# A change to a kernel

A Trainium2 kernel in raw Bass. Each change is traced through the code before it is run; then its result is given, and at the end why.

## The inputs

From the reference program:

~~~python
D_MODEL = 1024
BATCH = 1
SEQ = 256
DEPTH = 2
HEAD_DIM = 64
DIL_PATTERNS = ((128, 1), (512, 4), (2048, 16))
DIL_HEADS_PER_GROUP = 4
DIL_HEADS = len(DIL_PATTERNS) * DIL_HEADS_PER_GROUP
DIL_QBLOCK = 64
NA_HEADS = 8
GRID_W = 64
NA_ROWS_MAX = 8
NA_COLS = 16
NA_QCOLS = 16
D_FF = 2816
ROPE_THETA = 10000.0
RMS_EPS = 1e-6
NEG_INF = -1e30
DIL_QKV = 3 * DIL_HEADS * HEAD_DIM
NA_QKV = 3 * NA_HEADS * HEAD_DIM
IN_WIDTH = DIL_QKV + NA_QKV + 2 * D_MODEL
kernel_name = 'hybrid_dilated_neighbourhood_macaron'
_drawn_inputs = setup_inputs
def setup_inputs(seed: int = 0) -> dict:
    key = jax.random.key(seed)
    ks = jax.random.split(key, 14)
    f32 = jnp.float32
    def normal(k, shape, scale):
        return jax.random.normal(k, shape, f32) * scale
    def gain(k, shape):
        return 1.0 + 0.05 * jax.random.normal(k, shape, f32)
    return {
        'x': normal(ks[0], (BATCH, SEQ, D_MODEL), 1.0),
        'ffn1_norm': gain(ks[1], (DEPTH, D_MODEL)),
        'ffn1_w_up': normal(ks[2], (DEPTH, D_MODEL, 2 * D_FF), D_MODEL ** -0.5),
        'ffn1_w_down': normal(ks[3], (DEPTH, D_FF, D_MODEL), D_FF ** -0.5),
        'mix_norm': gain(ks[4], (DEPTH, D_MODEL)),
        'w_in': normal(ks[5], (DEPTH, D_MODEL, IN_WIDTH), D_MODEL ** -0.5),
        'na_rel_bias': normal(ks[6], (DEPTH, NA_HEADS, 2 * NA_ROWS_MAX - 1, 2 * NA_COLS - 1), 0.1),
        'w_branch_a': normal(ks[7], (DEPTH, DIL_HEADS_PER_GROUP * HEAD_DIM, D_MODEL), (DIL_HEADS_PER_GROUP * HEAD_DIM) ** -0.5),
        'w_branch_b': normal(ks[8], (DEPTH, NA_HEADS * HEAD_DIM, D_MODEL), (NA_HEADS * HEAD_DIM) ** -0.5),
        'w_out': normal(ks[9], (DEPTH, D_MODEL, D_MODEL), D_MODEL ** -0.5),
        'ffn2_norm': gain(ks[10], (DEPTH, D_MODEL)),
        'ffn2_w_up': normal(ks[11], (DEPTH, D_MODEL, 2 * D_FF), D_MODEL ** -0.5),
        'ffn2_w_down': normal(ks[12], (DEPTH, D_FF, D_MODEL), D_FF ** -0.5),
        'final_norm': gain(ks[13], (D_MODEL,)),
    }
def setup_inputs(seed=0):
    import zlib
    import numpy as np
    out = dict(_drawn_inputs(seed))
    spreads = {}
    factors = {'mix_norm': 3.63, 'na_rel_bias': 3.984}
    for name, (base, spread) in spreads.items():
        noise = np.random.default_rng([zlib.crc32(name.encode()), seed]).standard_normal(out[name].shape)
        drawn = base * np.exp(spread * noise) if base else spread * noise
        out[name] = jnp.asarray(drawn.astype(out[name].dtype))
    for name, factor in factors.items():
        out[name] = (out[name] * factor).astype(out[name].dtype)
    return out
~~~

## The kernel

This version passes the check below. Parts that the changes do not touch are left out, as marked.

~~~python
from contextlib import ExitStack
import concourse.bass as bass
import numpy as np
from concourse import mybir
ALU = mybir.AluOpType
ACT = mybir.ActivationFunctionType
F32 = mybir.dt.float32
F32R = mybir.dt.float32r
P = 128
SEQ = 256
TT = SEQ // P
D = 1024
KT = D // P
DEPTH = 2
D_FF = 2816
HD = 64
HALF = HD // 2
DIL_PATTERNS = ((128, 1), (512, 4), (2048, 16))
GROUPS = len(DIL_PATTERNS)
GROUP_HEADS = 4
DIL_HEADS = GROUPS * GROUP_HEADS
NA_HEADS = 8
HEADS = DIL_HEADS + NA_HEADS
GRID_W = 64
NA_COLS = 16
REL_ROWS, REL_COLS = 15, 31
DIL_W = DIL_HEADS * HD
NA_W = NA_HEADS * HD
NA_AT = 3 * DIL_W
GATE_AT = NA_AT + 3 * NA_W
IN_WIDTH = GATE_AT + 2 * D
EPS = 1e-6
NEG_INF = -1e30
NB = 512
UNIT = 2048
RING = 3
FC = 256
CHUNKS = D_FF // FC
F_UNITS = 3 * CHUNKS
M_UNITS = 30
L_UNITS = 2 * F_UNITS + M_UNITS
F1_AT, M_AT, F2_AT = 0, F_UNITS, F_UNITS + M_UNITS
assert F_UNITS % RING == 0 and M_UNITS % RING == 0
PHASES = 3
PAIRS = HEADS // 2
DIL_PAIRS = DIL_HEADS // 2
BIAS_ROWS = 6
V_AT, VC_AT, NQ_AT, G_AT, BA_AT, BB_AT, O_AT = 6, 8, 9, 15, 23, 24, 26
PROJ_CHUNKS = 12
QK_CHUNKS = (0, 1, 2, 5, 6)
Y_AT = 22
C_MASK = 0
C_NAMASK = C_MASK + GROUPS * TT * SEQ
C_COS = C_NAMASK + GRID_W
C_SIN = C_COS + TT * HALF
C_IDENT = C_SIN + TT * HALF
C_ALL = C_IDENT + P
def chunk_steps(i):
    if i < 4:
        return (2 * i, 2 * i + 1)
    if i == 4:
        return (VC_AT,)
    return (NQ_AT + 2 * (i - 5), NQ_AT + 2 * (i - 5) + 1)
def step_chunk(m):
    for i in range(PROJ_CHUNKS):
        if m in chunk_steps(i):
            return i, chunk_steps(i).index(m)
    return None, 0
def pair_step(p):
    return NQ_AT + p if p < DIL_PAIRS else G_AT + 1 + p - DIL_PAIRS
def step_pair(m):
    for p in range(PAIRS):
        if pair_step(p) == m:
            return p
    return None
def build(nc, x_in, gains, w_up, w_down, w_in, rel_bias, w_a, w_b, w_out, consts, out):
    bias_rows = nc.dram_tensor("bias_rows", [DEPTH, P, NA_HEADS, BIAS_ROWS, GRID_W], F32, kind="Internal").ap()
    with ExitStack() as ctx:
        def sb(name, shape, dt=F32):
            return ctx.enter_context(nc.sbuf_tensor(name, shape, dt))
        def sem(name):
            return ctx.enter_context(nc.semaphore(name))
# ... lines 83 to 89 left out
        qT = sb("qT", [P, PAIRS, SEQ])
        kT = sb("kT", [P, PAIRS, SEQ])
# ... lines 92 to 95 left out
        cst = sb("cst", [P, C_ALL])
        hT_hi = sb("hT_hi", [P, 2, SEQ], F32R)
        hT_lo = sb("hT_lo", [P, 2, SEQ], F32R)
# ... lines 99 to 129 left out
        ident = cst[:, C_IDENT:C_ALL]
        sum_sq, rstd, half_rstd, half_rstd2 = (stat[:, i, :] for i in range(4))
        minus_half, half, one_over_d, eps = (stat[:, i, :] for i in range(4, 8))
        bank = [ctx.enter_context(nc.psum_tensor(f"bank{i}", [P, NB], F32)) for i in range(8)]
        UP = (0, 1)
        TR = (2, 3)
        HT = 2
        ACC = ((4, 5), (6, 7))
        PROJ = ((0, 1), (4, 5))
        SC = (6, 7)
        PT, OB = 2, 3
        YT = (6, 7, 2)
        BANK_A = ((0, 1), (6, 7))
        BANK_B = ((4, 2), (5, 3))
        MT = (0, 1)
        x_loaded = sem("x_loaded")
        consts_loaded = sem("consts_loaded")
        gain_loaded = sem("gain_loaded")
        bias_spread = sem("bias_spread")
# ... lines 149 to 153 left out
        split_free = sem("split_free")
        x_updated = sem("x_updated")
# ... lines 156 to 158 left out
        xT_lo = sem("xT_lo")
# ... lines 160 to 166 left out
        hidden_done = sem("hidden_done")
        hT_done = sem("hT_done")
        hT_hi_done = sem("hT_hi_done")
        hT_lo_done = sem("hT_lo_done")
        acc_done = sem("acc_done")
        proj_done = sem("proj_done")
# ... lines 173 to 177 left out
        qkT_done = sem("qkT_done")
        qkT_read = sem("qkT_read")
# ... lines 180 to 209 left out
        HALF_MAJOR = ((0, 0), (1, 0), (0, 1), (1, 1))
        def unit_used(eng, l, at, u, c=None):
            n = l * L_UNITS + at + u + 1 + RING
            eng.wait_ge(split_free, n if c is None else n + c * 3)
# ... lines 214 to 220 left out
            def load_gain(row):
                sp.dma_start(gain[:, :], gains[row, :].partition_broadcast(P)).then_inc(gain_loaded, 16)
# ... lines 223 to 267 left out
            def feed_forward(f, l, at, next_gain):
                n0 = l * L_UNITS + at
                unit(n0, 0, up_unit(f, l, 0, 0))
                unit(n0 + 1, 1, up_unit(f, l, 0, 1))
                with sp.Fori(1, CHUNKS) as c:
                    unit(n0 + c * 3 - 1, 2, up_unit(f, l, c, 0))
                    unit(n0 + c * 3, 0, up_unit(f, l, c, 1))
                    unit(n0 + c * 3 + 1, 1, down_unit(f, l, c - 1))
                load_gain(next_gain)
                unit(n0 + F_UNITS - 1, 2, down_unit(f, l, CHUNKS - 1))
# ... lines 278 to 313 left out
        def _(pool):
            for tile, number in ((minus_half, -0.5), (half, 0.5), (one_over_d, 1.0 / D), (eps, EPS)):
                pool.memset(tile, number).then_inc(numbers_set, 1)
            for l in range(DEPTH):
                for a in range(2):
                    for r in range(BIAS_ROWS):
                        at = l * NA_HEADS * REL_ROWS * REL_COLS + (r - 2 - a + 7) * REL_COLS + NA_COLS - 1
                        src = bass.AP(rel_bias.tensor, at, [[REL_ROWS * REL_COLS, NA_HEADS], [-1, GRID_W], [1, GRID_W]])
                        dst = bias_rows[l, GRID_W * a:GRID_W * (a + 1), :, r, :].rearrange("q h k -> h q k")
                        pool.dma_start(dst, src).then_inc(bias_spread, 16)
            def norm_factors(ph):
                pool.wait_ge(squares_done, ph * TT + TT)
                pool.tensor_tensor(rstd, sum_sq, one_over_d, ALU.mult).then_inc(pool_chain, 1)
                pool.wait_ge(pool_chain, ph * 4 + 1)
                pool.tensor_tensor(rstd, rstd, eps, ALU.add).then_inc(pool_chain, 1)
                pool.wait_ge(pool_chain, ph * 4 + 2)
                pool.tensor_tensor(rstd, rstd, minus_half, ALU.pow).then_inc(pool_chain, 1)
                pool.wait_ge(pool_chain, ph * 4 + 3)
                pool.tensor_tensor(half_rstd, rstd, half, ALU.mult).then_inc(pool_chain, 1)
                pool.wait_ge(pool_chain, ph * 4 + 4)
                pool.tensor_tensor(half_rstd2, rstd, half_rstd, ALU.mult).then_inc(rstd_ready, 1)
            def rope(l, i):
                heads = qk_raw[:, :, :].rearrange("p t (h s d) -> p t h s d", h=8, s=2)
                turned = qk_rot.rearrange("p t (h s d) -> p t h s d", h=8, s=2)
                c = cos.unsqueeze(2).to_broadcast([P, TT, 8, HALF])
                s = sin.unsqueeze(2).to_broadcast([P, TT, 8, HALF])
                pool.wait_ge(proj_read, l * 16 + 2 * i + 2)
                if i >= 1:
                    pool.wait_ge(qkT_done, l * 5 + i)
                pool.tensor_tensor(rope_tmp[:, 2], heads[:, :, :, 1, :], c, ALU.mult).then_inc(rope_pool_part, 1)
                pool.tensor_tensor(rope_tmp[:, 3], heads[:, :, :, 0, :], s, ALU.mult).then_inc(rope_pool_part, 1)
                pool.wait_ge(rope_pool_part, l * 6 + 2 * i + 2)
                pool.tensor_tensor(turned[:, :, :, 1, :], rope_tmp[:, 2], rope_tmp[:, 3], ALU.add).then_inc(rope_pool, 1)
            pool.wait_ge(numbers_set, 4)
            pool.wait_ge(consts_loaded, 16)
            with pool.Fori(0, DEPTH) as l:
                norm_factors(l * PHASES)
                pool.wait_ge(bias_loaded, l * 16 + 16)
                rows = bias[:, :, :, :].rearrange("p h r k -> p (h r) k")
                pool.tensor_tensor(rows, rows, na_mask.unsqueeze(1).to_broadcast([P, NA_HEADS * BIAS_ROWS, GRID_W]),
                                   ALU.add).then_inc(bias_ready, 1)
                norm_factors(l * PHASES + 1)
                for i in range(GROUPS):
                    rope(l, i)
                pool.wait_ge(mix_ready, l + 1)
                pool.wait_ge(o_read, l * PAIRS + DIL_PAIRS)
                oh = o_dil[:, :, :, :].rearrange("p h t d -> p (h t) d")
                wts = mix_d[:, :, :].rearrange("p g j -> p (g j)").unsqueeze(2).to_broadcast([P, DIL_HEADS * TT, HD])
                pool.tensor_tensor(oh, oh, wts, ALU.mult).then_inc(mix_part, 1)
                pool.wait_ge(mix_part, l * 2 + 1)
                og = [o_dil[:, g * GROUP_HEADS:(g + 1) * GROUP_HEADS, :, :] for g in range(GROUPS)]
                pool.tensor_tensor(og[0], og[0], og[1], ALU.add).then_inc(mix_part, 1)
                pool.wait_ge(mix_part, l * 2 + 2)
                ya = y[:, :, 0:GROUP_HEADS * HD].rearrange("p t (h d) -> p h t d", h=GROUP_HEADS)
                pool.tensor_tensor(ya, og[0], og[2], ALU.add).then_inc(y_dil_done, 1)
                norm_factors(l * PHASES + 2)
            norm_factors(DEPTH * PHASES)
        @block.scalar
        def _(act):
            act.dma_start(x[:, :, :], x_in.rearrange("(t p) n -> p t n", p=P)).then_inc(x_loaded, 16)
            act.dma_start(cst[:, :], consts).then_inc(consts_loaded, 16)
            def hi(l, at, u, c=None):
                slot = (at + u) % RING
                n = l * L_UNITS + at + u
                turn = l * (L_UNITS // RING) + (at + u) // RING + 1
                if c is not None:
                    n = n + c * 3
                    turn = turn + c
                act.wait_ge(raw_arrived[slot], turn * 32)
                act.wait_ge(split_free, n + 1)
                act.activation(w_hi[slot][:, :], raw[slot][:, :], ACT.Copy).then_inc(hi_done, 1)
            def transposed_hi(ph):
                for g, (t, n) in enumerate(GROUP4):
                    act.wait_ge(xT_done, ph * 4 + g + 1)
                    act.activation(a_hi[:, 4 * n:4 * n + 4, t * P:(t + 1) * P],
                                   bank[TR[g % 2]][:, :].rearrange("p (k s) -> p k s", k=4), ACT.Copy).then_inc(xT_hi, 1)
            def sum_squares(ph):
                for t in range(TT):
                    act.activation(squares, x[:, t, :], ACT.Square, accum_out=sum_sq[:, t:t + 1]).then_inc(squares_done, 1)
                    if t == 0:
                        act.wait_ge(squares_done, ph * TT + 1)
            def feed_forward(l, f, at, prefetch):
                ph = l * PHASES + 2 * f
                ff = l * 2 + f
                transposed_hi(ph)
                act.wait_ge(xg_ready, ph * 4 + 4)
                sum_squares(ph)
                hi(l, at, 2)
                def tanh(c):
                    for t in range(TT):
                        if t == 0:
                            act.wait_ge(up_done, ff * CHUNKS + c + 1)
                        else:
                            unit_used(act, l, at, *((1, None) if isinstance(c, int) and c == 0 else (0, c)))
                        act.activation(tanh_g[:, t, :], bank[UP[t]][:, 0:FC], ACT.Tanh,
                                       scale=half_rstd[:, t:t + 1]).then_inc(tanh_done, 1)
                def hT_upper(c):
                    act.wait_ge(hT_done, ff * CHUNKS + c + 1)
                    act.activation(hT_hi[:, :, :], bank[HT][:, :].rearrange("p (k s) -> p k s", k=2),
                                   ACT.Copy).then_inc(hT_hi_done, 1)
                act.wait_ge(rstd_ready, ph + 1)
                tanh(0)
                with act.Fori(1, CHUNKS) as c:
                    hi(l, at, 0, c)
                    hi(l, at, 1, c)
                    hT_upper(c - 1)
                    hi(l, at, 2, c)
                    tanh(c)
                if prefetch:
                    hi(l, at, F_UNITS)
                hT_upper(CHUNKS - 1)
                if prefetch:
                    hi(l, at, F_UNITS + 1)
            def mixer(l):
                ph = l * PHASES + 1
                transposed_hi(ph)
                act.wait_ge(xg_ready, ph * 4 + 4)
                sum_squares(ph)
                for m in range(M_UNITS):
                    hi(l, M_AT, m + 2)
                    if m == 1:
                        act.wait_ge(rstd_ready, ph + 1)
                    for j, i in enumerate(QK_CHUNKS):
                        if m == chunk_steps(i)[-1] + 2:
                            act.wait_ge(qkT_done, l * 5 + j + 1)
                            for s in range(2):
                                ft = bank[PROJ[i % 2][s]][:, :].rearrange("p (f s) -> p f s", f=2)
                                if i < GROUPS:
                                    dst = (qT, kT)[s][:, 2 * i:2 * i + 2, :]
                                else:
                                    at = DIL_PAIRS + 2 * s
                                    dst = (qT, kT)[i - 5][:, at:at + 2, :]
                                is_q = (i < GROUPS and s == 0) or i == 5
                                act.activation(dst, ft, ACT.Copy, scale=HD ** -0.5 if is_q else 1.0).then_inc(qkT_read, 1)
                    i, _ = step_chunk(m - 1)
                    if i is not None and chunk_steps(i)[-1] == m - 1:
                        if 1 <= i < GROUPS or i == 5:
                            act.wait_ge(rope_dve, l * GROUPS + min(i, GROUPS))
                            act.wait_ge(rope_pool, l * GROUPS + min(i, GROUPS))
                        if i == 6:
                            act.wait_ge(qkT_done, l * 5 + 4)
# ... lines 455 to 479 left out
                                e = act.activation(probs[:, hh, t, :], probs[:, hh, t, :], ACT.Exp,
                                                   bias=neg_top[:, h, t:t + 1], accum_out=den[:, h, t:t + 1])
                            e.then_inc(exp_done, 1)
                    if m == pair_step(DIL_PAIRS - 1) + 1:
                        act.wait_ge(mix_exp_in, l + 1)
                        act.activation(mix_e[:, :, :], mix_d[:, :, :], ACT.Exp).then_inc(mix_exp, 1)
                    if m == Y_AT:
# ... lines 487 to 490 left out
                    if m == O_AT - 1:
                        for g, (t, n) in enumerate(HALF_MAJOR):
                            act.wait_ge(mT_done, l * 4 + g + 1)
                            act.activation(a_hi[:, 4 * n:4 * n + 4, t * P:(t + 1) * P],
                                           bank[MT[g % 2]][:, :].rearrange("p (k s) -> p k s", k=4),
                                           ACT.Copy).then_inc(mT_hi, 1)
            act.wait_ge(x_loaded, 16)
            with act.Fori(0, DEPTH) as l:
                hi(l, F1_AT, 0)
                hi(l, F1_AT, 1)
                feed_forward(l, 0, F1_AT, True)
                mixer(l)
                feed_forward(l, 1, F2_AT, False)
            act.wait_ge(x_updated, DEPTH * 12)
            sum_squares(DEPTH * PHASES)
        @block.vector
        def _(dve):
            for i in range(2 * RING):
                dve.memset(credits[:, i:i + 1], 0.0).then_inc((lo_done, split_free)[i % 2], 1)
            def lo(l, at, u, c=None):
                slot = (at + u) % RING
                n = l * L_UNITS + at + u
                if c is not None:
                    n = n + c * 3
                dve.wait_ge(hi_done, n + 1)
                dve.tensor_tensor(w_lo[slot][:, :], raw[slot][:, :], w_hi[slot][:, :].bitcast(F32),
                                  ALU.subtract).then_inc(lo_done, 1)
            def update(l, ph, end, g):
                t, n = GROUP4[g]
                k = (ph - 1) * 4 + g + 1
                if g < 3:
                    dve.wait_ge(acc_done, (ph - 1) * 3 + g + 1)
                else:
                    unit_used(dve, l, end, -1)
                part = x[:, t, n * NB:(n + 1) * NB]
                dve.scalar_tensor_tensor(part, bank[ACC[t][n]][:, :], 0.5, part, ALU.mult, ALU.add).then_inc(x_updated, 1)
                return k
# ... lines 528 to 533 left out
            def transposed_lo(ph, g):
                t, n = GROUP4[g]
                dve.wait_ge(xT_hi, ph * 4 + g + 1)
                dve.tensor_tensor(a_lo[:, 4 * n:4 * n + 4, t * P:(t + 1) * P],
                                  bank[TR[g % 2]][:, :].rearrange("p (k s) -> p k s", k=4),
                                  a_hi[:, 4 * n:4 * n + 4, t * P:(t + 1) * P].bitcast(F32),
                                  ALU.subtract).then_inc(xT_lo, 1)
            def phase_input(l, ph, at, with_update):
                dve.wait_ge(gain_loaded, ph * 16 + 16)
                for g in range(4):
                    k = update(l, ph, at, g) if with_update else None
                    scaled(ph, g, k)
                    if g >= 1:
                        transposed_lo(ph, g - 1)
                transposed_lo(ph, 3)
            def feed_forward(l, f, at, prefetch, with_update):
                ph = l * PHASES + 2 * f
                ff = l * 2 + f
                phase_input(l, ph, at, with_update)
                lo(l, at, 2)
                dve.wait_ge(rstd_ready, ph + 1)
                def hide(c):
                    for t in range(TT):
                        k = ff * 2 * CHUNKS + c * 2 + t + 1
                        dve.wait_ge(tanh_done, k)
                        dve.scalar_tensor_tensor(gated[:, t, :], tanh_g[:, t, :], 1.0, bank[UP[t]][:, 0:FC],
                                                 ALU.add, ALU.mult).then_inc(gated_done, 1)
                        dve.wait_ge(gated_done, k)
                        dve.scalar_tensor_tensor(hidden[:, t, :], gated[:, t, :], half_rstd2[:, t:t + 1],
                                                 bank[UP[t]][:, FC:2 * FC], ALU.mult, ALU.mult).then_inc(hidden_done, 1)
                def hT_lower(c):
                    dve.wait_ge(hT_hi_done, ff * CHUNKS + c + 1)
                    dve.tensor_tensor(hT_lo[:, :, :], bank[HT][:, :].rearrange("p (k s) -> p k s", k=2),
                                      hT_hi[:, :, :].bitcast(F32), ALU.subtract).then_inc(hT_lo_done, 1)
                hide(0)
                with dve.Fori(1, CHUNKS) as c:
                    lo(l, at, 0, c)
                    lo(l, at, 1, c)
                    hT_lower(c - 1)
                    lo(l, at, 2, c)
                    hide(c)
                if prefetch:
                    lo(l, at, F_UNITS)
                hT_lower(CHUNKS - 1)
                if prefetch:
                    lo(l, at, F_UNITS + 1)
            def rope(l, i):
                heads = qk_raw[:, :, :].rearrange("p t (h s d) -> p t h s d", h=8, s=2)
                turned = qk_rot.rearrange("p t (h s d) -> p t h s d", h=8, s=2)
# ... lines 583 to 650 left out
            def mixer(l):
                ph = l * PHASES + 1
                phase_input(l, ph, M_AT, True)
                for m in range(M_UNITS):
                    p = step_pair(m)
                    before = step_pair(m - 1)
                    for hh in range(2):
                        if before is not None:
                            probs_turned(l, 2 * before + hh)
                        if p is not None:
                            if p == DIL_PAIRS and hh == 0:
                                dve.wait_ge(bias_ready, l + 1)
                            masked(l, 2 * p + hh)
                    lo(l, M_AT, m + 2)
                    if m in (2, 4, 6):
                        rope(l, m // 2 - 1)
                    if before is not None:
                        products_read(l, before)
                    if before == DIL_PAIRS - 1:
                        mix_weights(l)
                    if m == Y_AT:
                        for j in range(3):
                            dve.wait_ge(yT_hi_done, l * 3 + j + 1)
                            dve.tensor_tensor(yT_lo[:, 2 * j:2 * j + 2, :],
                                              bank[YT[j]][:, :].rearrange("p (f s) -> p f s", f=2),
                                              yT_hi[:, 2 * j:2 * j + 2, :].bitcast(F32), ALU.subtract).then_inc(yT_lo_done, 1)
                    if m == BA_AT:
                        dve.wait_ge(gates_done, l * 8 + 8)
                        for g, (t, n) in enumerate(GROUP4):
                            if g < 3:
                                dve.wait_ge(a_done, l * 3 + g + 1)
                            else:
                                unit_used(dve, l, M_AT, BA_AT)
                            dve.scalar_tensor_tensor(merged[:, t, n * NB:(n + 1) * NB], gates[:, t, n * NB:(n + 1) * NB], 1.0,
                                                     bank[BANK_A[t][n]][:, :], ALU.add, ALU.mult).then_inc(a_read, 1)
                    if m == O_AT - 1:
                        dve.wait_ge(a_read, l * 4 + 4)
                        for g, (t, n) in enumerate(HALF_MAJOR):
                            if g < 3:
                                dve.wait_ge(b_done, l * 3 + g + 1)
                            else:
                                unit_used(dve, l, M_AT, O_AT - 1)
                            if g >= 1:
                                dve.wait_ge(merged_done, l * 4 + g)
                            dve.scalar_tensor_tensor(from_b, gates[:, t, D + n * NB:D + (n + 1) * NB], 1.0,
                                                     bank[BANK_B[t][n]][:, :], ALU.add, ALU.mult).then_inc(b_read, 1)
                            dve.wait_ge(b_read, l * 4 + g + 1)
                            part = merged[:, t, n * NB:(n + 1) * NB]
                            dve.tensor_tensor(part, part, from_b, ALU.add).then_inc(merged_done, 1)
                            if g >= 1:
                                merged_lo(l, g - 1)
                        merged_lo(l, 3)
            def merged_lo(l, g):
                t, n = HALF_MAJOR[g]
                dve.wait_ge(mT_hi, l * 4 + g + 1)
                dve.tensor_tensor(a_lo[:, 4 * n:4 * n + 4, t * P:(t + 1) * P],
                                  bank[MT[g % 2]][:, :].rearrange("p (k s) -> p k s", k=4),
                                  a_hi[:, 4 * n:4 * n + 4, t * P:(t + 1) * P].bitcast(F32),
                                  ALU.subtract).then_inc(mT_lo, 1)
            dve.wait_ge(x_loaded, 16)
            dve.wait_ge(consts_loaded, 16)
            with dve.Fori(0, DEPTH) as l:
                lo(l, F1_AT, 0)
                lo(l, F1_AT, 1)
                feed_forward(l, 0, F1_AT, True, False)
                mixer(l)
                feed_forward(l, 1, F2_AT, False, True)
                for g in range(4):
                    update(l, l * PHASES + 3, L_UNITS, g)
                dve.wait_ge(x_updated, l * 12 + 12)
            dve.wait_ge(gain_loaded, (DEPTH * PHASES + 1) * 16)
            dve.wait_ge(rstd_ready, DEPTH * PHASES + 1)
            for t in range(TT):
                dve.scalar_tensor_tensor(xg[:, t, :], x[:, t, :], rstd[:, t:t + 1], gain[:, :],
                                         ALU.mult, ALU.mult).then_inc(result_ready, 1)
        @block.tensor
        def _(pe):
# ... lines 728 to 731 left out
            def split_ready(l, at, u, c=None):
                n = l * L_UNITS + at + u
                if c is not None:
                    n = n + c * 3
                pe.wait_ge(lo_done, n + 1 + RING)
            def cols(slot, t, a, dst, start, stop, js=range(4), nk=4):
                w = UNIT // nk
                for j in js:
                    k = nk * a + j
                    mm = product(dst[:, 0:w], a_hi[:, k, t * P:(t + 1) * P], a_lo[:, k, t * P:(t + 1) * P],
                                 w_hi[slot][:, j * w:(j + 1) * w], w_lo[slot][:, j * w:(j + 1) * w],
                                 start and j == 0, stop and j == nk - 1)
                return mm
            def rows(slot, s_hi, s_lo, k0, t, n, dst, start, stop):
                for j in range(2):
                    at = j * D + n * NB
                    mm = product(dst[:, :], s_hi[:, k0 + j, t * P:(t + 1) * P], s_lo[:, k0 + j, t * P:(t + 1) * P],
                                 w_hi[slot][:, at:at + NB], w_lo[slot][:, at:at + NB], start and j == 0, stop and j == 1)
                return mm
            def input_transposes(ph, gs):
                for g in gs:
                    t, n = GROUP4[g]
                    pe.wait_ge(xg_ready, ph * 4 + g + 1)
                    if g >= 2:
                        pe.wait_ge(xT_lo, ph * 4 + g - 1)
                    for j in range(4):
                        c = n * NB + j * P
                        tr = pe.transpose(bank[TR[g % 2]][:, j * P:(j + 1) * P], xg[:, t, c:c + P], ident)
                    tr.then_inc(xT_done, 1)
            def feed_forward(l, f, at):
                ph = l * PHASES + 2 * f
                ff = l * 2 + f
                def up(c, a, t, slot):
                    mm = cols(slot, t, a, bank[UP[t]], a == 0, a == 1)
                    if t == 1:
                        mm.then_inc(split_free, 1)
                    elif a == 1:
                        mm.then_inc(up_done, 1)
                def turn(c):
                    pe.wait_ge(hidden_done, ff * 2 * CHUNKS + c * 2 + 2)
                    for j in range(2):
                        for t in range(TT):
                            tr = pe.transpose(bank[HT][:, j * SEQ + t * P:j * SEQ + (t + 1) * P],
                                              hidden[:, t, j * P:(j + 1) * P], ident)
                    tr.then_inc(hT_done, 1)
                def down(c, slot, start, stop):
                    pe.wait_ge(hT_lo_done, ff * CHUNKS + c + 1)
                    for g, (t, n) in enumerate(GROUP4):
                        mm = rows(slot, hT_hi, hT_lo, 0, t, n, bank[ACC[t][n]], start, stop)
                        if g == 3:
                            mm.then_inc(split_free, 1)
                        elif stop:
                            mm.then_inc(acc_done, 1)
                input_transposes(ph, (0, 1))
                split_ready(l, at, 0)
                pe.wait_ge(xT_lo, ph * 4 + 1)
                up(0, 0, 0, 0)
                input_transposes(ph, (2, 3))
                pe.wait_ge(xT_lo, ph * 4 + 3)
                up(0, 0, 1, 0)
                split_ready(l, at, 1)
                up(0, 1, 0, 1)
                pe.wait_ge(xT_lo, ph * 4 + 4)
                up(0, 1, 1, 1)
                def chunk(c, first):
                    split_ready(l, at, -1, c)
                    for t in range(TT):
                        pe.wait_ge(hidden_done, ff * 2 * CHUNKS + (c - 1) * 2 + t + 1)
                        up(c, 0, t, 2)
                    turn(c - 1)
                    split_ready(l, at, 0, c)
                    for t in range(TT):
                        up(c, 1, t, 0)
                    split_ready(l, at, 1, c)
                    down(c - 1, 1, first, False)
                chunk(1, True)
                with pe.Fori(2, CHUNKS) as c:
                    chunk(c, False)
                turn(CHUNKS - 1)
                split_ready(l, at, F_UNITS - 1)
                down(CHUNKS - 1, 2, False, True)
            def qk_transposes(l, j, i):
                if i < GROUPS:
                    pe.wait_ge(rope_dve, l * GROUPS + i + 1)
                    pe.wait_ge(rope_pool, l * GROUPS + i + 1)
                    src = qk_rot
                else:
                    pe.wait_ge(proj_read, l * 16 + 2 * i + 2)
                    src = qk_raw
                for f in range(4):
                    for t in range(TT):
                        at = (f % 2) * SEQ + t * P
                        tr = pe.transpose(bank[PROJ[i % 2][f // 2]][:, at:at + P], src[:, t, f * P:(f + 1) * P], ident)
                tr.then_inc(qkT_done, 1)
# ... lines 826 to 832 left out
            def turn_probs(l, h):
                pe.wait_ge(exp_done, l * HEADS + h + 1)
                if h >= 1:
                    pe.wait_ge(probsT_read, l * HEADS + h)
                for k in range(TT):
                    for t in range(TT):
                        tr = pe.transpose(bank[PT][:, k * SEQ + t * P:k * SEQ + (t + 1) * P],
                                          probs[:, h % 2, t, k * P:(k + 1) * P], ident)
                tr.then_inc(probsT_done, 1)
            def times_v(l, h):
# ... lines 843 to 848 left out
                for t in range(TT):
                    for k in range(TT):
                        at = (hh * TT + t) * HD
                        mm = pe.matmul(bank[OB][:, at:at + HD], probsT[:, hh, k, t * P:(t + 1) * P],
                                       v[:, k, h * HD:(h + 1) * HD], start=k == 0, stop=k == TT - 1)
                mm.then_inc(pv_done, 1)
            def mixer(l):
                ph = l * PHASES + 1
                input_transposes(ph, (0, 1))
                for m in range(O_AT):
                    slot = (M_AT + m) % RING
                    p, before = step_pair(m), step_pair(m - 1)
                    for j, i in enumerate(QK_CHUNKS):
                        if m == chunk_steps(i)[-1] + 2:
                            qk_transposes(l, j, i)
                    if before is not None:
                        turn_probs(l, 2 * before)
                    if p is not None:
                        pe.wait_ge(qkT_read, l * 10 + (2 * (p // 2) + 2 if p < DIL_PAIRS else 10))
                        if p >= 1:
                            pe.wait_ge(scores_read, l * HEADS + 2 * p)
# ... lines 870 to 882 left out
                    if i is not None:
# ... lines 884 to 891 left out
                        last = a == len(chunk_steps(i)) - 1
                        nk = 8 if i == 4 else 4
                        for t in range(TT):
                            if m < 2:
                                if m == 0 and t == 1:
                                    input_transposes(ph, (2, 3))
                                pe.wait_ge(xT_lo, ph * 4 + 2 * t + m + 1)
                            for q in range(2):
                                js = range(q * nk // 2, (q + 1) * nk // 2)
                                mm = cols(slot, t, a, bank[PROJ[i % 2][t]], a == 0, last, js, nk)
                                if q == 1 and t == 1:
                                    mm.then_inc(split_free, 1)
                                elif q == 1 and last:
                                    mm.then_inc(proj_done, 1)
# ... lines 906 to 941 left out
                for j in range(4):
# ... lines 943 to 946 left out
                    for g, (t, n) in enumerate(GROUP4):
# ... lines 948 to 950 left out
                        if g == 3:
                            mm.then_inc(split_free, 1)
                        elif j == 3:
                            mm.then_inc(acc_done, 1)
                    if j == 0:
                        merged_transposes((2, 3))
            pe.wait_ge(consts_loaded, 16)
            with pe.Fori(0, DEPTH) as l:
                feed_forward(l, 0, F1_AT)
                mixer(l)
                feed_forward(l, 1, F2_AT)
_INS = ["ffn1_w_up", "ffn1_w_down", "ffn2_w_up", "ffn2_w_down", "w_in", "na_rel_bias", "w_branch_a", "w_branch_b", "w_out"]
# ... lines 963 to 979 left out
    parts.append(np.eye(P, dtype=np.float32))
    return np.concatenate(parts, axis=1)
def kernel(**inputs):
# ... lines 983 to 990 left out
    ap = {name: nc.dram_tensor(f"{name}_dram", a.shape, F32, kind="ExternalInput").ap() for name, a in arrays.items()}
    out = nc.dram_tensor("out_dram", (SEQ, D), F32, kind="ExternalOutput").ap()
# ... lines 993 to 997 left out
~~~

## The check

Each version is built for the chip and then run in the instruction-level simulator with its race detector on. The run must end, and the outputs must be finite and agree with the reference within bounds. A version can fail by a data race, a semaphore race, a deadlock, NaN or inf, wrong values, a read of memory that it has not written, or a refusal by the build. The simulator fills memory that was never written with NaN and refuses most reads of bytes that still belong to an earlier tile.

## Change 1, to the kernel above

~~~diff
--- before.py
+++ after.py
@@ -142,7 +142,8 @@
         BANK_A = ((0, 1), (6, 7))
         BANK_B = ((4, 2), (5, 3))
         MT = (0, 1)
-        x_loaded = sem("x_loaded")
+        x_loaded = [sem(f"x_loaded{t}") for t in range(TT)]
+        ident_loaded = sem("ident_loaded")
         consts_loaded = sem("consts_loaded")
         gain_loaded = sem("gain_loaded")
         bias_spread = sem("bias_spread")
@@ -314,13 +315,6 @@
         def _(pool):
             for tile, number in ((minus_half, -0.5), (half, 0.5), (one_over_d, 1.0 / D), (eps, EPS)):
                 pool.memset(tile, number).then_inc(numbers_set, 1)
-            for l in range(DEPTH):
-                for a in range(2):
-                    for r in range(BIAS_ROWS):
-                        at = l * NA_HEADS * REL_ROWS * REL_COLS + (r - 2 - a + 7) * REL_COLS + NA_COLS - 1
-                        src = bass.AP(rel_bias.tensor, at, [[REL_ROWS * REL_COLS, NA_HEADS], [-1, GRID_W], [1, GRID_W]])
-                        dst = bias_rows[l, GRID_W * a:GRID_W * (a + 1), :, r, :].rearrange("q h k -> h q k")
-                        pool.dma_start(dst, src).then_inc(bias_spread, 16)
             def norm_factors(ph):
                 pool.wait_ge(squares_done, ph * TT + TT)
                 pool.tensor_tensor(rstd, sum_sq, one_over_d, ALU.mult).then_inc(pool_chain, 1)
@@ -345,9 +339,16 @@
                 pool.wait_ge(rope_pool_part, l * 6 + 2 * i + 2)
                 pool.tensor_tensor(turned[:, :, :, 1, :], rope_tmp[:, 2], rope_tmp[:, 3], ALU.add).then_inc(rope_pool, 1)
             pool.wait_ge(numbers_set, 4)
+            norm_factors(0)
+            for l in range(DEPTH):
+                for a in range(2):
+                    for r in range(BIAS_ROWS):
+                        at = l * NA_HEADS * REL_ROWS * REL_COLS + (r - 2 - a + 7) * REL_COLS + NA_COLS - 1
+                        src = bass.AP(rel_bias.tensor, at, [[REL_ROWS * REL_COLS, NA_HEADS], [-1, GRID_W], [1, GRID_W]])
+                        dst = bias_rows[l, GRID_W * a:GRID_W * (a + 1), :, r, :].rearrange("q h k -> h q k")
+                        pool.dma_start(dst, src).then_inc(bias_spread, 16)
             pool.wait_ge(consts_loaded, 16)
             with pool.Fori(0, DEPTH) as l:
-                norm_factors(l * PHASES)
                 pool.wait_ge(bias_loaded, l * 16 + 16)
                 rows = bias[:, :, :, :].rearrange("p h r k -> p (h r) k")
                 pool.tensor_tensor(rows, rows, na_mask.unsqueeze(1).to_broadcast([P, NA_HEADS * BIAS_ROWS, GRID_W]),
@@ -367,11 +368,12 @@
                 ya = y[:, :, 0:GROUP_HEADS * HD].rearrange("p t (h d) -> p h t d", h=GROUP_HEADS)
                 pool.tensor_tensor(ya, og[0], og[2], ALU.add).then_inc(y_dil_done, 1)
                 norm_factors(l * PHASES + 2)
-            norm_factors(DEPTH * PHASES)
+                norm_factors(l * PHASES + 3)
         @block.scalar
         def _(act):
-            act.dma_start(x[:, :, :], x_in.rearrange("(t p) n -> p t n", p=P)).then_inc(x_loaded, 16)
-            act.dma_start(cst[:, :], consts).then_inc(consts_loaded, 16)
+            act.dma_start(x[:, 0, :], x_in[0:P, :]).then_inc(x_loaded[0], 16)
+            act.dma_start(ident, consts[:, C_IDENT:C_ALL]).then_inc(ident_loaded, 16)
+            act.dma_start(x[:, 1, :], x_in[P:SEQ, :]).then_inc(x_loaded[1], 16)
             def hi(l, at, u, c=None):
                 slot = (at + u) % RING
                 n = l * L_UNITS + at + u
@@ -387,12 +389,20 @@
                     act.wait_ge(xT_done, ph * 4 + g + 1)
                     act.activation(a_hi[:, 4 * n:4 * n + 4, t * P:(t + 1) * P],
                                    bank[TR[g % 2]][:, :].rearrange("p (k s) -> p k s", k=4), ACT.Copy).then_inc(xT_hi, 1)
-            def sum_squares(ph):
+            def sum_squares(ph, last=False):
                 for t in range(TT):
+                    if last:
+                        act.wait_ge(x_updated, DEPTH * 12 - 2 + 2 * t)
                     act.activation(squares, x[:, t, :], ACT.Square, accum_out=sum_sq[:, t:t + 1]).then_inc(squares_done, 1)
                     if t == 0:
                         act.wait_ge(squares_done, ph * TT + 1)
-            def feed_forward(l, f, at, prefetch):
+            def next_hi(l, f, at, u):
+                if f == 0:
+                    hi(l, at, F_UNITS + u)
+                else:
+                    with act.If(DEPTH - 1 - l):
+                        hi(l, at, F_UNITS + u)
+            def feed_forward(l, f, at):
                 ph = l * PHASES + 2 * f
                 ff = l * 2 + f
                 transposed_hi(ph)
@@ -408,9 +418,11 @@
                         act.activation(tanh_g[:, t, :], bank[UP[t]][:, 0:FC], ACT.Tanh,
                                        scale=half_rstd[:, t:t + 1]).then_inc(tanh_done, 1)
                 def hT_upper(c):
-                    act.wait_ge(hT_done, ff * CHUNKS + c + 1)
-                    act.activation(hT_hi[:, :, :], bank[HT][:, :].rearrange("p (k s) -> p k s", k=2),
-                                   ACT.Copy).then_inc(hT_hi_done, 1)
+                    for t in range(TT):
+                        toks = slice(t * P, (t + 1) * P)
+                        act.wait_ge(hT_done, ff * 2 * CHUNKS + c * 2 + t + 1)
+                        act.activation(hT_hi[:, :, toks], bank[HT][:, :].rearrange("p (k s) -> p k s", k=2)[:, :, toks],
+                                       ACT.Copy).then_inc(hT_hi_done, 1)
                 act.wait_ge(rstd_ready, ph + 1)
                 tanh(0)
                 with act.Fori(1, CHUNKS) as c:
@@ -419,11 +431,9 @@
                     hT_upper(c - 1)
                     hi(l, at, 2, c)
                     tanh(c)
-                if prefetch:
-                    hi(l, at, F_UNITS)
+                next_hi(l, f, at, 0)
                 hT_upper(CHUNKS - 1)
-                if prefetch:
-                    hi(l, at, F_UNITS + 1)
+                next_hi(l, f, at, 1)
             def mixer(l):
                 ph = l * PHASES + 1
                 transposed_hi(ph)
@@ -433,18 +443,6 @@
                     hi(l, M_AT, m + 2)
                     if m == 1:
                         act.wait_ge(rstd_ready, ph + 1)
-                    for j, i in enumerate(QK_CHUNKS):
-                        if m == chunk_steps(i)[-1] + 2:
-                            act.wait_ge(qkT_done, l * 5 + j + 1)
-                            for s in range(2):
-                                ft = bank[PROJ[i % 2][s]][:, :].rearrange("p (f s) -> p f s", f=2)
-                                if i < GROUPS:
-                                    dst = (qT, kT)[s][:, 2 * i:2 * i + 2, :]
-                                else:
-                                    at = DIL_PAIRS + 2 * s
-                                    dst = (qT, kT)[i - 5][:, at:at + 2, :]
-                                is_q = (i < GROUPS and s == 0) or i == 5
-                                act.activation(dst, ft, ACT.Copy, scale=HD ** -0.5 if is_q else 1.0).then_inc(qkT_read, 1)
                     i, _ = step_chunk(m - 1)
                     if i is not None and chunk_steps(i)[-1] == m - 1:
                         if 1 <= i < GROUPS or i == 5:
@@ -480,6 +478,18 @@
                                 e = act.activation(probs[:, hh, t, :], probs[:, hh, t, :], ACT.Exp,
                                                    bias=neg_top[:, h, t:t + 1], accum_out=den[:, h, t:t + 1])
                             e.then_inc(exp_done, 1)
+                    for j, i in enumerate(QK_CHUNKS):
+                        if m == chunk_steps(i)[-1] + 2:
+                            act.wait_ge(qkT_done, l * 5 + j + 1)
+                            for s in range(2):
+                                ft = bank[PROJ[i % 2][s]][:, :].rearrange("p (f s) -> p f s", f=2)
+                                if i < GROUPS:
+                                    dst = (qT, kT)[s][:, 2 * i:2 * i + 2, :]
+                                else:
+                                    at = DIL_PAIRS + 2 * s
+                                    dst = (qT, kT)[i - 5][:, at:at + 2, :]
+                                is_q = (i < GROUPS and s == 0) or i == 5
+                                act.activation(dst, ft, ACT.Copy, scale=HD ** -0.5 if is_q else 1.0).then_inc(qkT_read, 1)
                     if m == pair_step(DIL_PAIRS - 1) + 1:
                         act.wait_ge(mix_exp_in, l + 1)
                         act.activation(mix_e[:, :, :], mix_d[:, :, :], ACT.Exp).then_inc(mix_exp, 1)
@@ -494,15 +504,16 @@
                             act.activation(a_hi[:, 4 * n:4 * n + 4, t * P:(t + 1) * P],
                                            bank[MT[g % 2]][:, :].rearrange("p (k s) -> p k s", k=4),
                                            ACT.Copy).then_inc(mT_hi, 1)
-            act.wait_ge(x_loaded, 16)
+            hi(0, F1_AT, 0)
+            act.dma_start(cst[:, 0:C_IDENT], consts[:, 0:C_IDENT]).then_inc(consts_loaded, 16)
+            hi(0, F1_AT, 1)
+            for t in range(TT):
+                act.wait_ge(x_loaded[t], 16)
             with act.Fori(0, DEPTH) as l:
-                hi(l, F1_AT, 0)
-                hi(l, F1_AT, 1)
-                feed_forward(l, 0, F1_AT, True)
+                feed_forward(l, 0, F1_AT)
                 mixer(l)
-                feed_forward(l, 1, F2_AT, False)
-            act.wait_ge(x_updated, DEPTH * 12)
-            sum_squares(DEPTH * PHASES)
+                feed_forward(l, 1, F2_AT)
+            sum_squares(DEPTH * PHASES, True)
         @block.vector
         def _(dve):
             for i in range(2 * RING):
@@ -546,7 +557,13 @@
                     if g >= 1:
                         transposed_lo(ph, g - 1)
                 transposed_lo(ph, 3)
-            def feed_forward(l, f, at, prefetch, with_update):
+            def next_lo(l, f, at, u):
+                if f == 0:
+                    lo(l, at, F_UNITS + u)
+                else:
+                    with dve.If(DEPTH - 1 - l):
+                        lo(l, at, F_UNITS + u)
+            def feed_forward(l, f, at, with_update):
                 ph = l * PHASES + 2 * f
                 ff = l * 2 + f
                 phase_input(l, ph, at, with_update)
@@ -562,9 +579,11 @@
                         dve.scalar_tensor_tensor(hidden[:, t, :], gated[:, t, :], half_rstd2[:, t:t + 1],
                                                  bank[UP[t]][:, FC:2 * FC], ALU.mult, ALU.mult).then_inc(hidden_done, 1)
                 def hT_lower(c):
-                    dve.wait_ge(hT_hi_done, ff * CHUNKS + c + 1)
-                    dve.tensor_tensor(hT_lo[:, :, :], bank[HT][:, :].rearrange("p (k s) -> p k s", k=2),
-                                      hT_hi[:, :, :].bitcast(F32), ALU.subtract).then_inc(hT_lo_done, 1)
+                    for t in range(TT):
+                        toks = slice(t * P, (t + 1) * P)
+                        dve.wait_ge(hT_hi_done, ff * 2 * CHUNKS + c * 2 + t + 1)
+                        dve.tensor_tensor(hT_lo[:, :, toks], bank[HT][:, :].rearrange("p (k s) -> p k s", k=2)[:, :, toks],
+                                          hT_hi[:, :, toks].bitcast(F32), ALU.subtract).then_inc(hT_lo_done, 1)
                 hide(0)
                 with dve.Fori(1, CHUNKS) as c:
                     lo(l, at, 0, c)
@@ -572,11 +591,9 @@
                     hT_lower(c - 1)
                     lo(l, at, 2, c)
                     hide(c)
-                if prefetch:
-                    lo(l, at, F_UNITS)
+                next_lo(l, f, at, 0)
                 hT_lower(CHUNKS - 1)
-                if prefetch:
-                    lo(l, at, F_UNITS + 1)
+                next_lo(l, f, at, 1)
             def rope(l, i):
                 heads = qk_raw[:, :, :].rearrange("p t (h s d) -> p t h s d", h=8, s=2)
                 turned = qk_rot.rearrange("p t (h s d) -> p t h s d", h=8, s=2)
@@ -651,6 +668,7 @@
             def mixer(l):
                 ph = l * PHASES + 1
                 phase_input(l, ph, M_AT, True)
+                dve.wait_ge(consts_loaded, 16)
                 for m in range(M_UNITS):
                     p = step_pair(m)
                     before = step_pair(m - 1)
@@ -707,14 +725,14 @@
                                   bank[MT[g % 2]][:, :].rearrange("p (k s) -> p k s", k=4),
                                   a_hi[:, 4 * n:4 * n + 4, t * P:(t + 1) * P].bitcast(F32),
                                   ALU.subtract).then_inc(mT_lo, 1)
-            dve.wait_ge(x_loaded, 16)
-            dve.wait_ge(consts_loaded, 16)
+            lo(0, F1_AT, 0)
+            for t in range(TT):
+                dve.wait_ge(x_loaded[t], 16)
+            lo(0, F1_AT, 1)
             with dve.Fori(0, DEPTH) as l:
-                lo(l, F1_AT, 0)
-                lo(l, F1_AT, 1)
-                feed_forward(l, 0, F1_AT, True, False)
+                feed_forward(l, 0, F1_AT, False)
                 mixer(l)
-                feed_forward(l, 1, F2_AT, False, True)
+                feed_forward(l, 1, F2_AT, True)
                 for g in range(4):
                     update(l, l * PHASES + 3, L_UNITS, g)
                 dve.wait_ge(x_updated, l * 12 + 12)
@@ -768,15 +786,16 @@
                     elif a == 1:
                         mm.then_inc(up_done, 1)
                 def turn(c):
-                    pe.wait_ge(hidden_done, ff * 2 * CHUNKS + c * 2 + 2)
-                    for j in range(2):
-                        for t in range(TT):
+                    for t in range(TT):
+                        pe.wait_ge(hidden_done, ff * 2 * CHUNKS + c * 2 + t + 1)
+                        for j in range(2):
                             tr = pe.transpose(bank[HT][:, j * SEQ + t * P:j * SEQ + (t + 1) * P],
                                               hidden[:, t, j * P:(j + 1) * P], ident)
-                    tr.then_inc(hT_done, 1)
+                        tr.then_inc(hT_done, 1)
                 def down(c, slot, start, stop):
-                    pe.wait_ge(hT_lo_done, ff * CHUNKS + c + 1)
                     for g, (t, n) in enumerate(GROUP4):
+                        if n == 0:
+                            pe.wait_ge(hT_lo_done, ff * 2 * CHUNKS + c * 2 + t + 1)
                         mm = rows(slot, hT_hi, hT_lo, 0, t, n, bank[ACC[t][n]], start, stop)
                         if g == 3:
                             mm.then_inc(split_free, 1)
@@ -786,13 +805,14 @@
                 split_ready(l, at, 0)
                 pe.wait_ge(xT_lo, ph * 4 + 1)
                 up(0, 0, 0, 0)
-                input_transposes(ph, (2, 3))
-                pe.wait_ge(xT_lo, ph * 4 + 3)
-                up(0, 0, 1, 0)
+                input_transposes(ph, (2,))
                 split_ready(l, at, 1)
+                pe.wait_ge(xT_lo, ph * 4 + 2)
                 up(0, 1, 0, 1)
-                pe.wait_ge(xT_lo, ph * 4 + 4)
-                up(0, 1, 1, 1)
+                input_transposes(ph, (3,))
+                for a in range(2):
+                    pe.wait_ge(xT_lo, ph * 4 + 3 + a)
+                    up(0, a, 1, a)
                 def chunk(c, first):
                     split_ready(l, at, -1, c)
                     for t in range(TT):
@@ -855,12 +875,20 @@
             def mixer(l):
                 ph = l * PHASES + 1
                 input_transposes(ph, (0, 1))
-                for m in range(O_AT):
+                for t in range(TT):
+                    for a in range(2):
+                        split_ready(l, M_AT, a)
+                        pe.wait_ge(xT_lo, ph * 4 + 2 * t + a + 1)
+                        mm = cols((M_AT + a) % RING, t, a, bank[PROJ[0][t]], a == 0, a == 1)
+                        if t == 1:
+                            mm.then_inc(split_free, 1)
+                        else:
+                            if a == 1:
+                                mm.then_inc(proj_done, 1)
+                            input_transposes(ph, (2 + a,))
+                for m in range(2, O_AT):
                     slot = (M_AT + m) % RING
                     p, before = step_pair(m), step_pair(m - 1)
-                    for j, i in enumerate(QK_CHUNKS):
-                        if m == chunk_steps(i)[-1] + 2:
-                            qk_transposes(l, j, i)
                     if before is not None:
                         turn_probs(l, 2 * before)
                     if p is not None:
@@ -892,10 +920,10 @@
                         last = a == len(chunk_steps(i)) - 1
                         nk = 8 if i == 4 else 4
                         for t in range(TT):
-                            if m < 2:
-                                if m == 0 and t == 1:
-                                    input_transposes(ph, (2, 3))
-                                pe.wait_ge(xT_lo, ph * 4 + 2 * t + m + 1)
+                            if t == 1:
+                                for j, turned in enumerate(QK_CHUNKS):
+                                    if m == chunk_steps(turned)[-1] + 2:
+                                        qk_transposes(l, j, turned)
                             for q in range(2):
                                 js = range(q * nk // 2, (q + 1) * nk // 2)
                                 mm = cols(slot, t, a, bank[PROJ[i % 2][t]], a == 0, last, js, nk)
@@ -954,7 +982,7 @@
                             mm.then_inc(acc_done, 1)
                     if j == 0:
                         merged_transposes((2, 3))
-            pe.wait_ge(consts_loaded, 16)
+            pe.wait_ge(ident_loaded, 16)
             with pe.Fori(0, DEPTH) as l:
                 feed_forward(l, 0, F1_AT)
                 mixer(l)
~~~

### Trace

1. Hunks in order.
- Semaphores: `x_loaded` becomes one per token tile, and `ident_loaded` is new.
- Pool: the `bias_rows` DMAs (`bias_spread`) move behind a hoisted `norm_factors(0)`; the loop ends with `norm_factors(l * PHASES + 3)`.
- ACT loads: `x` in two DMAs, `ident` alone.
- `sum_squares` gains `last` (waits on `x_updated`); `next_hi` prefetches under `act.If`.
- `hT_upper`: one read of `bank[HT]` per `t`; `hT_done` and `hT_hi_done` count twice per chunk.
- ACT mixer: the `qT`/`kT` copy block (`qkT_done`, `qkT_read`, `PROJ` banks) moves later in step `m`.
- ACT prologue: `hi(0, F1_AT, 0/1)` hoisted, the rest of `cst` loaded between them.
- DVE: `next_lo` under `dve.If`; `hT_lower` per `t` (`bank[HT]`, `hT_lo`, `hT_lo_done`); `consts_loaded` wait moves into `mixer`; `lo(0, F1_AT, 0/1)` hoisted.
- PE: `turn` and `down` signal and wait per `t`; the first `up` calls are reordered (`UP`, `TR` banks, `xT_lo`, `split_free`, `up_done`).
- PE mixer: steps 0 and 1 peeled out; `qk_transposes` moves before `t == 1`; the first wait is `ident_loaded`.

2. `bank[HT]`, the writes. `HT = 2`, one tensor of [128, 512] fp32, which is one 2 KiB bank. The new `turn(c)` waits `hidden_done >= ff*22 + 2c + t + 1`, writes `bank[HT][:, j * SEQ + t * P : ...]` and runs `tr.then_inc(hT_done, 1)` inside the `t` loop. For ff = 0, c = 0: t = 0 writes columns 0–127 and 256–383, then `hT_done` = 1. Then t = 1 writes columns 128–255 and 384–511, and `hT_done` = 2. All 128 partitions are written, so all four quadrants.

3. `bank[HT]`, the ACT reads. `hT_upper(0)` at t = 0 waits `hT_done >= 0 + 0 + 0 + 1 = 1` and reads `[:, :, 0:128]` of the `k=2` view, columns 0–127 and 256–383. At t = 1 it waits for 2. The counts match for c = 5 (11, 12) and c = 10 (21, 22), and ff = 1 starts at 23. The bytes read are always written first.

4. Is the ACT read at t = 0 ordered with the PE writes at t = 1? The only wait in front of the t = 1 transposes is `hidden_done >= 2` for c = 0. In `chunk(1, True)` the loop before `turn(c - 1)` has already waited `hidden_done >= (c - 1) * 2 + t + 1`, which is 1 and 2. So that wait is met, and PE goes straight from the t = 0 pair to the t = 1 pair. ACT's read needs only `hT_done >= 1`, plus the waits of `hi(l, at, 0, c)` and `hi(l, at, 1, c)` before it. For c = 1 these are units n = 3 and 4, waiting `split_free >= 4` and `>= 5`. The DVE memsets give 3 credits, and `up(0, 0, 1, 0)` and `up(0, 1, 1, 1)` give 4 and 5. Both are issued before `chunk(1)`, so these waits say nothing about `turn(0)`. PE waits on no `hT_hi_done` value inside `turn`. The ACT read of bank 2 and the PE write of bank 2 are unordered. The Trainium skill, "PSUM — Partial Sum Buffer", states that two engines on one bank and quadrant collide even at disjoint columns, and that PSUM must be guarded by bank, not by address. The old single `hT_done` increment after all four transposes gave that guard; the change removes it.

5. Is DVE kept apart from ACT on the same bank? `hT_lower(0)` at t = 0 waits `hT_hi_done >= 1` and reads `bank[HT]` columns 0–127 and 256–383. ACT then waits `hT_done >= 2` and reads columns 128–255 and 384–511, with no wait on `hT_lo_done`. DVE's t = 0 read and ACT's t = 1 read do not wait for each other and can overlap in time. The same skill page counts a ScalarE read against a VectorE read as a collision too. DVE's t = 0 read also knows only `hT_done >= 1`, so it is unordered with the t = 1 transposes as well. This recurs in all 11 chunks of all four feed-forwards.

6. Reuse across chunks. `turn(c)` follows `down(c - 1, ...)` on PE, which waits `hT_lo_done >= 2(c-1) + t + 1` when `n == 0`. `GROUP4` is left out; the waits `xT_lo >= 1, 3, 2, 4` of the passing `up` calls fit (0,0), (0,1), (1,0), (1,1). The t = 1 wait at g = 2 then covers both DVE reads before the next `turn`. `hT_upper(c)` rewrites `hT_hi` after `hT_done` from a transpose issued behind `down(c - 1)`; the Trainium skill, "TensorE: Matmul & The Clock Gate", gives matmuls completing in program order, which closes this.

7. Reordered first `up` calls. `input_transposes(ph, (2,))` waits `xT_lo >= 1` before rewriting `bank[TR[0]]`, and `(3,)` waits `xT_lo >= 2`. `up(0, a, t)` waits for group 2t + a + 1. Each `UP` bank still gets its start matmul first. `split_free` is incremented at (t=1, a=0) and (t=1, a=1), after the t = 0 users of each slot. ACT's `tanh(0)` at t = 1 needs `split_free >= 0 + 1 + 1 + 3 = 5`, reached by the last `up`. Both counts hold, and the peeled mixer steps follow the same pattern on banks 0 and 1.

8. Prefetch and prologue. `hi(l, F2_AT, F_UNITS + u)` gives n = 96l + 63 + 33 + u = 96(l+1) + u, slot u, turn 32l + 33, the same as `hi(l + 1, F1_AT, u)`. The `If` skips it for l = 1. `hi_done` therefore still rises in order of n. Pool calls `norm_factors` for phases 0, then 1, 2, 3, then 4, 5, 6, as before. With `bias_loaded` now waited after phase 0 and the spread DMAs behind it, the SP side of `bias_spread` is left out and cannot be traced.

9. Constants and final squares. `ident` and `cst[:, 0:C_IDENT]` are disjoint byte ranges on separate semaphores. PE waits `ident_loaded`; Pool and the DVE mixer wait `consts_loaded`. The last `sum_squares` waits `x_updated >= 22` for t = 0 and `>= 24` for t = 1. The final four updates give 21 to 24, with t = 0 in the first two, which covers each read.

10. Moved `qk_transposes`. Chunk 0 is turned at m = 3, the last step of chunk 1, into `PROJ[0]`, banks 0 and 1, while chunk 1 uses banks 4 and 5. At m = 5 chunk 1 goes to banks 4 and 5 beside chunk 2 on 0 and 1. At m = 12 and 14 steps have a chunk, so the `if i is not None` branch runs. The ACT copies keep their `qkT_done` wait. The waits that guard reuse of these banks sit in left-out lines of `mixer`, so nothing is concluded here.

11. Weighing. The counts agree, so no deadlock or semaphore fault shows in the printed lines. The unordered pairs on `bank[HT]` in steps 4 and 5 are missing orderings on every schedule, first met in `turn(0)` of the first feed-forward, before any mixer code. The bytes are disjoint, so only a bank-level conflict check reports it. The forecast is a data race as a PSUM bank conflict on bank 2.

Verdict before the run: it fails with a data race (chance of passing: 14 in 100).

### Result

The version failed with a data race.

~~~text
PsumBankConflict: PSUM bank conflict (core 0): Activation READ(bank2) and the earlier PE WRITE(bank2) both use PSUM bank 2, partitions 0-31, and nothing orders them: the earlier instruction is PE instruction #92 and engine Activation is only synchronized with PE instructions through #90.
Prior Instruction I-2680 :  PE Matmult out=[dt.float32@bank2_set+384:[[512, 128], [1, 128]]] in=[dt.float32@cst_set+1728:[[1856, 128], [1, 128]], dt.float32@probsT_set+384:[[1024, 128], [1, 128]]] start_tensor_calc=True stop_tensor_calc=True is_transpose=True tile_size=(128, 128) tile_position=(0, 0)  update:S[hT_done]++1
Current Instruction I-970 : ACT Activation wait:S[hT_done]>=R[Activation_tmp_967] out=[dt.float32r@hT_hi_set:[[512, 128], [256, 2], [1, 128]]] in=[dt.float32@bank2_set:[[512, 128], [256, 2], [1, 128]], 0, 1, 0] func=ActivationFunctionType.Copy  update:S[hT_hi_done]++1
~~~

## Trying a fix

Steps 4 and 5 found it: the ACT copy counted by `hT_hi_done` reads bank 2, and PE #92, the t = 1 transpose at column 384, lies past the ordered #90. Each token half needs its own bank; bank 3, idle here, keeps the split.

~~~diff
--- before.py
+++ after.py
@@ -134,5 +134,5 @@
         UP = (0, 1)
         TR = (2, 3)
-        HT = 2
+        HT = (2, 3)
         ACC = ((4, 5), (6, 7))
         PROJ = ((0, 1), (4, 5))
@@ -422,5 +422,5 @@
                         toks = slice(t * P, (t + 1) * P)
                         act.wait_ge(hT_done, ff * 2 * CHUNKS + c * 2 + t + 1)
-                        act.activation(hT_hi[:, :, toks], bank[HT][:, :].rearrange("p (k s) -> p k s", k=2)[:, :, toks],
+                        act.activation(hT_hi[:, :, toks], bank[HT[t]][:, 0:SEQ].rearrange("p (k s) -> p k s", k=2),
                                        ACT.Copy).then_inc(hT_hi_done, 1)
                 act.wait_ge(rstd_ready, ph + 1)
@@ -583,5 +583,5 @@
                         toks = slice(t * P, (t + 1) * P)
                         dve.wait_ge(hT_hi_done, ff * 2 * CHUNKS + c * 2 + t + 1)
-                        dve.tensor_tensor(hT_lo[:, :, toks], bank[HT][:, :].rearrange("p (k s) -> p k s", k=2)[:, :, toks],
+                        dve.tensor_tensor(hT_lo[:, :, toks], bank[HT[t]][:, 0:SEQ].rearrange("p (k s) -> p k s", k=2),
                                           hT_hi[:, :, toks].bitcast(F32), ALU.subtract).then_inc(hT_lo_done, 1)
                 hide(0)
@@ -790,5 +790,5 @@
                         pe.wait_ge(hidden_done, ff * 2 * CHUNKS + c * 2 + t + 1)
                         for j in range(2):
-                            tr = pe.transpose(bank[HT][:, j * SEQ + t * P:j * SEQ + (t + 1) * P],
+                            tr = pe.transpose(bank[HT[t]][:, j * P:(j + 1) * P],
                                               hidden[:, t, j * P:(j + 1) * P], ident)
                         tr.then_inc(hT_done, 1)
~~~

With one bank per half, PE on t = 1 no longer meets ACT on t = 0, nor ACT on t = 1 DVE on t = 0. Bank 3 is free once `xT_lo` reaches ph * 4 + 4, and `down` waits for both `hT_lo_done` counts before either bank is rewritten. No count changes. The risk left is the moved mixer code, whose guards for `PROJ` reuse are left out, and any left-out use of `HT`. Chance of passing: 84 in 100.

The patched version passed the check.

The patched version passed, though it was not run on a chip. This cures the fault and keeps the per-token signals, giving up nothing of the change; bank 3 is idle in the feed-forward once `transposed_lo` has read it. "Each token half needs its own bank" is too strong: added waits on the shared bank would also order the accesses, at the cost of overlap. The `PROJ` guards remain unread, and no hunk ran alone. Of steps 4 and 5, step 4 alone names the reported pair; step 5 is about the DVE read of the same bank. No printed line needs the same mend.

## Why change 1 failed

The deciding rule is in the Trainium skill, "PSUM — Partial Sum Buffer": two engines that access one bank and quadrant at the same time collide whatever the columns. In the passing kernel one `hT_done` increment followed all four transposes, and one ACT copy of the whole bank preceded the DVE read, so PE, ACT and DVE took turns. On a chip an overlap raises `PSUM_COLLISION` (status 1004) and mostly gives the reader wrong data, by that page.

The trace in hindsight. Step 4 decided it. Recounted, one detail is false: step 6 credits the waits `xT_lo >= 1, 3, 2, 4` to the passing `up` calls, but the waits placed directly before those calls are for 1, 3 and 4, with no `xT_lo` wait directly before `up(0, 1, 0, 1)`. The sequence 1, 3, 2, 4 belongs to the passing mixer's `pe.wait_ge(xT_lo, ph * 4 + 2 * t + m + 1)`, which fits the same order of `GROUP4`, so the verdict does not change.

The failing run stopped at this conflict, so it did not test step 5's DVE conflicts on `bank[HT]`; the patched version separates them by bank. Step 6 inferred the order of `GROUP4` from the `xT_lo` waits, and steps 7 and 9 rest on that order. Steps 8 (`bias_spread`) and 10 (bank reuse by `qk_transposes`) were left open on left-out lines; the patched version keeps those edits and passed, which settles them for the check only.

To carry over. When one completion signal over a PSUM tensor is split into per-part signals, check whether the parts share a bank and quadrant. If they do, and nothing else orders the accesses, a reader released by the first part can overlap the PE writes and the other engine's reads of the next part, even at disjoint columns.
